# A change to a kernel

A Trainium2 kernel in raw Bass. Each change is traced through the code before it is run; then its result is given, and at the end why.

## The inputs

From the reference program:

~~~python
D_MODEL = 2048
BATCH = 1
SEQ = 256
DEPTH = 1
CHUNK = 64
Q_BLOCK = 128
FOX_HEADS = 8
FOX_HEAD_DIM = 128
DIFF_HEADS = 8
DIFF_QK_DIM = 64
DIFF_HEAD_DIM = 2 * DIFF_QK_DIM
ROPE_DIM = DIFF_QK_DIM // 4
ROPE_THETA = 500000.0
D_FF = 5504
CONV_WIDTH = 3
EPS = 1e-6
NEG_INF = -1e30
FOX_W = FOX_HEADS * FOX_HEAD_DIM
DIFF_W = DIFF_HEADS * DIFF_HEAD_DIM
MIX_W = FOX_W + DIFF_W
IN_COLS = 3 * FOX_W + FOX_HEADS + 3 * DIFF_W
kernel_name = "hybrid_fox_diffattn_convffn"
_drawn_inputs = setup_inputs
def setup_inputs(seed: int = 0) -> dict:
    key = jax.random.key(seed)
    ks = jax.random.split(key, 20)
    f32 = jnp.float32
    nrm = lambda k, shape, s: jax.random.normal(k, shape, f32) * s
    gain = lambda k, shape: 1.0 + 0.02 * jax.random.normal(k, shape, f32)
    return {
        "x": jax.random.normal(ks[0], (BATCH, SEQ, D_MODEL), f32),
        "norm1_g": gain(ks[1], (DEPTH, D_MODEL)),
        "w_in": nrm(ks[2], (DEPTH, D_MODEL, IN_COLS), D_MODEL ** -0.5),
        "b_forget": 3.0 + 0.5 * jax.random.normal(ks[3], (DEPTH, FOX_HEADS), f32),
        "fox_q_g": gain(ks[4], (DEPTH, FOX_HEAD_DIM)),
        "fox_k_g": gain(ks[5], (DEPTH, FOX_HEAD_DIM)),
        "diff_q_g": gain(ks[6], (DEPTH, DIFF_QK_DIM)),
        "diff_k_g": gain(ks[7], (DEPTH, DIFF_QK_DIM)),
        "lam_q1": nrm(ks[8], (DEPTH, DIFF_QK_DIM), 0.1),
        "lam_k1": nrm(ks[9], (DEPTH, DIFF_QK_DIM), 0.1),
        "lam_q2": nrm(ks[10], (DEPTH, DIFF_QK_DIM), 0.1),
        "lam_k2": nrm(ks[11], (DEPTH, DIFF_QK_DIM), 0.1),
        "diff_subln_g": gain(ks[12], (DEPTH, DIFF_HEAD_DIM)),
        "w_out": nrm(ks[13], (DEPTH, MIX_W, D_MODEL), MIX_W ** -0.5),
        "norm2_g": gain(ks[14], (DEPTH, D_MODEL)),
        "w_up": nrm(ks[15], (DEPTH, D_MODEL, 2 * D_FF), D_MODEL ** -0.5),
        "conv_w": nrm(ks[16], (DEPTH, CONV_WIDTH, 2 * D_FF), CONV_WIDTH ** -0.5),
        "conv_b": nrm(ks[17], (DEPTH, 2 * D_FF), 0.02),
        "w_down": nrm(ks[18], (DEPTH, D_FF, D_MODEL), D_FF ** -0.5),
    }
def setup_inputs(seed=0):
    import zlib
    import numpy as np
    out = dict(_drawn_inputs(seed))
    spreads = {}
    factors = {'norm1_g': 2.754,
     'fox_q_g': 8.0,
     'fox_k_g': 8.0,
     'diff_q_g': 4.749,
     'diff_k_g': 5.14,
     'lam_k1': 8.0,
     'lam_q2': 8.0,
     'diff_subln_g': 5.8,
     'norm2_g': 4.179,
     'conv_b': 4.385}
    for name, (base, spread) in spreads.items():
        noise = np.random.default_rng([zlib.crc32(name.encode()), seed]).standard_normal(out[name].shape)
        drawn = base * np.exp(spread * noise) if base else spread * noise
        out[name] = __import__('jax').numpy.asarray(drawn.astype(out[name].dtype))
    for name, factor in factors.items():
        out[name] = (out[name] * factor).astype(out[name].dtype)
    return out
~~~

## The kernel

This version passes the check below. Parts that the changes do not touch are left out, as marked.

~~~python
from contextlib import ExitStack
import numpy as np
import concourse.bass as bass
from concourse import mybir
F32 = mybir.dt.float32
F32R = mybir.dt.float32r
ALU = mybir.AluOpType
ACT = mybir.ActivationFunctionType
AX_X = mybir.AxisListType.X
P = 128
S, D, F = 256, 2048, 5504
H = 8
# ... lines 13 to 72 left out
def hybrid_layer_kernel(nc, xT_d, xtok_d, w0_d, win_d, wrest_d, const_d, row_d, vec_d, out_d):
# ... lines 74 to 76 left out
    with ExitStack() as ctx:
# ... lines 78 to 82 left out
        raw = sb("raw", RING * PW)
# ... lines 84 to 196 left out
        t_added, t_hi, t_lo, t_used = sem("t_added"), sem("t_hi"), sem("t_lo"), sem("t_used")
        s_added, s_hi, s_lo = sem("s_added"), sem("s_hi"), sem("s_lo")
# ... lines 199 to 237 left out
        def x1_block(o, m, blk, at=0, n=BLOCK):
# ... lines 239 to 248 left out
        def fresh(d):
            return d - FT not in KEPT
        def a_order():
            return [d for o in range(2) for d in SEVEN[o] if fresh(d)]
        def a_count(d):
            return a_order().index(d if fresh(d) else d - FT)
# ... lines 255 to 402 left out
        def _(pe):
# ... lines 404 to 622 left out
            def seven_pieces(d, o):
# ... lines 624 to 648 left out
                pe.wait_ge(s_lo, a_count(d) + 1)
                product(own[0][1], a_sum(3), b(1, 1))
                pe.wait_ge(t_lo, 2 * n + 1)
                product(shared_bank(o, 2), a_sum(0), b_sum(0), first, last)
                product(shared_bank(o, 3), a_sum(2), b_sum(1), first, last)
                pe.wait_ge(t_lo, 2 * n + 2)
# ... lines 655 to 687 left out
        def _(act):
# ... lines 689 to 1079 left out
            def down_split(s):
                d = s + 4
                split_hi(DOWN0 + d, d % RING, (DOWN0 + d) // RING + 1, PW if seven(d) is None else BLOCK)
                act_hi(d, d % FT, d % RING)
                if seven(d - 1) is not None:
                    if fresh(d - 1):
# ... lines 1086 to 1096 left out
        def _(dve):
# ... lines 1098 to 1133 left out
            def norm_apply(f, p, kind, v=None):
                n = 4 if kind == "fox" else 8
                w = 2 * M * HD // n
                v = p if v is None else v
# ... lines 1138 to 1253 left out
            def before_split(f, kind, b, at, trail=False, p_blocks=False):
                if b == at["scores"]:
                    row_maxima(f, kind)
                if b == at["scores"] + 1:
                    normalise(f, kind)
                    if p_blocks and at is not BLOCK_AT:
# ... lines 1260 to 1317 left out
            def frame(f, p, kind, next_kind, at=None, trail=False, last=False, forget=False, turn=False, spill=False,
                      p_blocks=True):
                for b in range(8):
# ... lines 1321 to 1323 left out
                    if b == 7:
                        norm_stats(f + 1, next_kind)
                        if p_blocks and at is BLOCK_AT:
# ... lines 1327 to 1470 left out
                dve.transpose(utT[:, at], ut[:, at]).then_inc(u_turned, 1)
            def conv_taps(pb, t, gate, par, tiles):
                i, c = pb * BATCH + t, 0 if gate else 4
                y, y1, n = conv_half(y1_t, t % 2, gate), conv_half(y2_t, t % 2, gate), t if gate else tiles + t
                dve.wait_ge(g_y2 if gate else v_y2, i + 1)
                dve.scalar_tensor_tensor(out=y1, in0=pre_conv(par, n, 1), scalar=tile(conv, i, 1, 8, c + 1),
                                         in1=y1, op0=ALU.mult, op1=ALU.add).then_inc(g_y1 if gate else v_y1, 1)
                dve.wait_ge(g_y1 if gate else v_y1, i + 1)
                if gate and not (isinstance(i, int) and i < 2):
                    dve.wait_ge(g_silu, i - 1)
                dve.scalar_tensor_tensor(out=y, in0=pre_conv(par, n, 0), scalar=tile(conv, i, 1, 8, c),
                                         in1=y1, op0=ALU.mult, op1=ALU.add).then_inc(g_y if gate else v_y, 1)
            def gate_times_value(pb, t):
                i = pb * BATCH + t
                dve.wait_ge(v_y, i + 1)
                dve.wait_ge(g_silu, i + 1)
                dve.tensor_tensor(tile(a_all, i), silu_t[:, t % 2 * S:(t % 2 + 1) * S], conv_half(y1_t, t % 2, False),
                                  ALU.mult).then_inc(a_done, 1)
            def up_steps(pb, s, par, tiles=BATCH):
                if s in (1, 2):
                    turn_up(pb, s - 1, tiles * P)
                if s >= 10:
                    conv_taps(pb, (s - 10) // 2, s % 2 == 0, par, tiles)
                if s in (13, 14):
                    gate_times_value(pb, s - 13)
            def late_steps(pb, s, par):
                if s in (0, 3):
                    conv_taps(pb, 3, s == 0, par, BATCH)
                if s in (4, 5):
                    gate_times_value(pb, s - 2)
            def tail_steps(f):
                if f in (9, 10):
                    turn_up(FULL, f - 9, LW)
                for j in range(3):
                    if f - j in CONV_TAIL:
                        pb, t, tiles = CONV_TAIL[f - j]
                        if j < 2:
                            conv_taps(pb, t, j == 0, pb % 2, tiles)
                        else:
                            gate_times_value(pb, t)
            def act_lo(d, kt, s):
                dve.wait_ge(a_hi, d + 1)
                ast = a_s[:, s * 2 * S:(s + 1) * 2 * S]
                dve.tensor_tensor(part(ast, 1), by_half(tile(a_all, kt)), part(f32(ast), 0), ALU.subtract).then_inc(a_lo, 1)
            def up_batch(nb, par, post=True, spill=True, ahead=UW, last=False):
                for s in range(KT):
                    if not post and s == 1:
                        x1_add(OUT_BLOCKS - 1)
                    split_lo(nb * KT + (UP0 + s + 4), s % RING, 2 * (ahead if s >= 12 else LW if last else UW))
                    if not post and s < 9:
                        x1_steps(OUT_BLOCKS - 2 + (s > 0), (s + 7) % 8)
                    if last and s >= 12:
                        act_lo(s - 12, s - 12, s % RING)
                    if spill:
                        late_steps(nb - 2, s, par)
                    if last and s in (1, 2):
                        turn_up(FULL - 1, s - 1, UW)
                    elif post and not last:
                        up_steps(nb - 1, s, 1 - par)
                    if not post and s == 8:
                        pads = uT[:].rearrange("p (n q) -> p n q", q=UB)[:, :, 0:2]
                        dve.wait_ge(piece_used, UP0)
                        dve.memset(pads, 0.0).then_inc(pad_set, 1)
                    if not post and s == 13:
                        dve.wait_ge(x1sq_done, M * OUT_BLOCKS)
                        dve.tensor_reduce(r2n[:], x1sum[:].rearrange("p (b m) -> p m b", m=M), AX_X, ALU.add).then_inc(x1sum_done, 1)
                        dve.wait_ge(x1sum_done, 1)
                        dve.tensor_scalar(r2_ms[:], r2n[:], 1.0 / D, EPS, ALU.mult, ALU.add).then_inc(r2_in, 1)
                        newton(r2[:], r2_ms[:], r2g[:], r2n[:], r2_guess, 1, r2_sq, r2_half, r2_ready)
            dve.wait_ge(conv_landed, 16)
            up_batch(0, 0, post=False, spill=False)
            dve.wait_ge(pad_set, 1)
            up_batch(1, 1, spill=False)
            up_batch(2, 0)
            with dve.Fori(1, 4) as i:
                up_batch(i * 2 + 1, 1)
                up_batch(i * 2 + 2, 0)
            up_batch(FULL - 1, 1, ahead=LW)
            up_batch(FULL, 0, last=True)
            def a_sums(d):
# ... lines 1551 to 1556 stand in the diff
                dve.tensor_tensor(s_raw(2), down_a(kt, 0), down_a(kt, 1), ALU.subtract).then_inc(s_added, 1)
                dve.wait_ge(s_added, 4 * n + 1)
                dve.tensor_tensor(s_raw(1), s_raw(0), down_a(kt, 0), ALU.subtract).then_inc(s_added, 1)
            def a_last_sum(d):
                n, kt = a_count(d), d % FT
                dve.wait_ge(s_added, 4 * n + 3)
                dve.tensor_tensor(s_raw(3), down_a(kt + 1, 0), s_raw(1), ALU.subtract).then_inc(s_added, 1)
            def first_sums(d):
                n, s = seven(d), d % RING
# ... lines 1566 to 1571 stand in the diff
            def second_sum(d):
                n, s = seven(d), d % RING
                dve.wait_ge(t_added, 3 * n + 1)
                dve.tensor_tensor(t_raw(2), slot(raw, s + 1, BLOCK, BLOCK), t_raw(0), ALU.subtract).then_inc(t_added, 1)
            def third_sum(d):
                n, s = seven(d), d % RING
                dve.wait_ge(t_added, 3 * n + 2)
                dve.tensor_tensor(t_raw(3), slot(raw, s + 1, BLOCK), t_raw(2), ALU.subtract).then_inc(t_added, 1)
            def sums_lo(n, first):
                dve.wait_ge(t_hi, 2 * n + (1 if first else 2))
                c = 0 if first else 2 * BLOCK
                dve.tensor_tensor(sums_lo_t[:, c:c + 2 * BLOCK], t_raw(c // BLOCK, 2),
                                  f32(sums_hi_t[:, c:c + 2 * BLOCK]), ALU.subtract).then_inc(t_lo, 1)
            def a_sums_lo(d):
                dve.wait_ge(s_hi, a_count(d) + 1)
                dve.tensor_tensor(a_sum_low(d), s_raw(0, 4), f32(a_sum_high(d)),
                                  ALU.subtract).then_inc(s_lo, 1)
            def down_split(s):
                d = s + 4
# ... lines 1591 to 1596 stand in the diff
                act_lo(d, d % FT, d % RING)
                if at is not None:
                    third_sum(d)
                if behind is not None:
# ... lines 1601 to 1611 stand in the diff
                m6, m5, m7 = [bank(shared_bank(o, i)) for i in (1, 2, 3)]
                if step == 0:
                    dve.wait_ge(m1_taken, 1 + count // 3)
                    dve.tensor_tensor(t_raw(1), m6, t_raw(0), ALU.add).then_inc(m_added, 1)
                    dve.tensor_tensor(x1[0][0], x1[0][0], t_raw(0), ALU.add).then_inc(x1_seven, 1)
                if step == 1:
                    dve.wait_ge(m_added, count + 1)
                    dve.tensor_tensor(t_raw(2), m5, t_raw(1), ALU.add).then_inc(m_added, 1)
                    dve.tensor_tensor(t_raw(3), m7, t_raw(1), ALU.add).then_inc(m_added, 1)
                if step == 2:
                    dve.wait_ge(m_added, count + 2)
                    dve.tensor_tensor(x1[0][1], x1[0][1], t_raw(2), ALU.add).then_inc(x1_seven, 1)
                    dve.tensor_tensor(x1[1][1], x1[1][1], t_raw(2), ALU.add).then_inc(x1_seven, 1)
                if step == 3:
                    dve.wait_ge(m_added, count + 3)
                    dve.tensor_tensor(x1[1][0], x1[1][0], t_raw(3), ALU.add).then_inc(x1_seven, 1)
                    dve.wait_ge(x1_seven, done + 3)
                    dve.tensor_tensor(x1[1][1], m7, x1[1][1], ALU.add).then_inc(x1_seven, 1)
            def add_x1(o, blocks):
                if SEVEN[o]:
                    dve.wait_ge(x1_seven, 5 * (o and bool(SEVEN[0])) + 5)
                for n, (m, blk) in blocks:
                    if n < 3 + o:
                        dve.wait_ge(tile_summed, 3 * o + n + 1)
                    else:
                        dve.wait_ge(piece_used, DOWN0 + FT)
                    x1 = x1_block(o, m, blk)
                    dve.tensor_tensor(x1, bank(down_bank(o, m, blk)), x1, ALU.add).then_inc(o_done, 1)
                if o == 1:
                    dve.wait_ge(piece_used, ALL_PIECES)
                    dve.wait_ge(o_done, 8)
                    x1 = x1_block(o, *BLOCKS[3], HALF, HALF)
                    dve.tensor_tensor(x1, bank(down_bank(0, 0, 0), 0, HALF), x1, ALU.add).then_inc(o_done, 1)
            numbered = list(enumerate(BLOCKS))
            for s in range(DOWN_PIECES - 4):
                down_split(s)
                if s < 40:
                    tail_steps(s)
                if ADD_AT <= s < ADD_AT + 2:
                    add_x1(0, numbered[2 * (s - ADD_AT):2 * (s - ADD_AT) + 2])
                for o in range(2):
                    if SEVEN[o] and 0 <= s - SEVEN[o][-1] - 3 < 4:
                        add_seven(o, s - SEVEN[o][-1] - 3)
            for s in range(DOWN_PIECES - 4, SEVEN[1][-1] + 7):
                add_seven(1, s - SEVEN[1][-1] - 3)
            add_x1(1, numbered)
        @block.gpsimd
        def _(pool):
            def gain_tables():
                for m in range(M):
                    at = m * TW // M
                    table = trig[:, at:at + TW // M].rearrange("p (n a d) -> p n a d", n=4, a=2)
                    angles = const[:, C_TRIG + m * 4 * ROPE_HALF:C_TRIG + (m + 1) * 4 * ROPE_HALF]
                    angles = angles.rearrange("p (a d) -> p a d", a=2).unsqueeze(1).to_broadcast([P, 4, 2, 2 * ROPE_HALF])
                    gains = row[:, R_DG:R_BF].rearrange("p (n d) -> p n d", n=4)
                    last = pool.tensor_tensor(table, angles, gains.unsqueeze(2).to_broadcast([P, 4, 2, 2 * ROPE_HALF]),
                                              ALU.mult)
                last.then_inc(trig_ready, 1)
            def rotate(f, p):
                pool.wait_ge(normed, f)
                q4 = qn[:, p * 2 * M * HD:(p + 1) * 2 * M * HD].rearrange("p (n d) -> p n d", d=DQK)[:, :, 0:2 * ROPE_HALF]
                prod = rope[:, p * TW:(p + 1) * TW].rearrange("p (n a d) -> p n a d", n=8, a=2)
                table = trig[:].rearrange("p (n a d) -> p n a d", n=8, a=2)
                pool.tensor_tensor(prod, q4.unsqueeze(2).to_broadcast([P, 8, 2, 2 * ROPE_HALF]), table,
                                   ALU.mult).then_inc(rope_prod, 1)
                pool.wait_ge(rope_prod, f)
                pool.tensor_tensor(q4.rearrange("p n (a d) -> p n a d", a=2), prod[:, :, :, 0:ROPE_HALF],
                                   prod[:, :, :, ROPE_HALF:2 * ROPE_HALF], ALU.add).then_inc(rope_done, 1)
            pool.memset(const[:, C_DM + P:C_DM + 2 * P], 0.0)
            pool.memset(const[:, C_FM + P:C_FM + 2 * P], 0.0)
            pool.wait_ge(const_landed, 16)
            pool.tensor_copy(const[:, C_DM + 2 * P:C_DM + 3 * P], const[:, C_DM:C_DM + P]).then_inc(chunk_ready, 1)
            pool.wait_ge(gains_ready, 1)
            gain_tables()
            pool.wait_ge(trig_ready, 1)
            with pool.Fori(0, H // 2) as i:
                rotate(i * 2 + 1, 0)
                rotate(i * 2 + 2, 1)
            pool.wait_ge(fox_landed, 32)
            pool.tensor_copy(const[:, C_FM + 2 * P:C_FM + 3 * P], const[:, C_FM:C_FM + P])
# ... lines 1692 to 1752 left out
~~~

## The check

Each version is built for the chip and then run in the instruction-level simulator with its race detector on. The run must end, and the outputs must be finite and agree with the reference within bounds. A version can fail by a data race, a semaphore race, a deadlock, NaN or inf, wrong values, a read of memory that it has not written, or a refusal by the build. The simulator fills memory that was never written with NaN and refuses most reads of bytes that still belong to an earlier tile. The race detector takes semaphore waits and drains, with what follows from them, as order. Queue order serves between TensorE's matmuls and transposes, except in the row-tile case below; on another engine it does not order a compute instruction's write after an earlier compute instruction's read, whatever the distance. It also counts as data races, when nothing orders them, two engines on one PSUM bank and 32-partition quadrant, reads included; two matmuls from different row tiles of one tiling mode into one bank and quadrant; and two Pool instructions in which different Q7 cores both read or both write the same 16 partitions, the cores being counted from each operand's start partition. A wait on an engine's compute instruction covers its earlier compute instructions. Most reads of SBUF or PSUM bytes last written under another tensor's name are refused, padding included.

## Change 1, to the kernel above

~~~diff
--- before.py
+++ after.py
@@ -1551,6 +1551,7 @@
                 n, kt = a_count(d), d % FT
                 dve.wait_ge(a_done, kt + 2)
                 dve.wait_ge(s_hi, n)
+                dve.wait_ge(s_lo, n)
                 if n == 0:
                     dve.wait_ge(piece_used, DOWN0)
                 dve.tensor_tensor(s_raw(0), down_a(kt, 1), down_a(kt + 1, 1), ALU.add).then_inc(s_added, 1)
@@ -1566,6 +1567,7 @@
                 for k in range(2):
                     dve.wait_ge(raw_landed[s + k], ((DOWN0 + d) // RING + 1 - AHEAD // RING) * 16)
                 dve.wait_ge(t_hi, 2 * n)
+                dve.wait_ge(t_lo, 2 * n)
                 right = raw[:, s * PW:(s + 2) * PW].rearrange("p (k c) -> p k c", k=2)[:, :, BLOCK:PW]
                 left = slot(raw, s).rearrange("p (b c) -> p b c", b=2)
                 dve.tensor_tensor(t_raw(0, 2).rearrange("p (b c) -> p b c", b=2), right, left, ALU.subtract).then_inc(t_added, 1)
@@ -1591,6 +1593,8 @@
                 before, at, behind, trail = [seven(c) for c in (d + 1, d, d - 1, d - 2)]
                 if trail is not None:
                     sums_lo(trail, False)
+                if at is not None:
+                    first_sums(d)
                 split_lo(DOWN0 + d, d % RING, PW if at is None else BLOCK)
                 if at is not None:
                     second_sum(d)
@@ -1601,11 +1605,9 @@
                     if fresh(d - 1):
                         a_sums_lo(d - 1)
                     sums_lo(behind, True)
-                if before is not None:
-                    if fresh(d + 1):
-                        a_sums(d + 1)
-                        a_last_sum(d + 1)
-                    first_sums(d + 1)
+                if before is not None and fresh(d + 1):
+                    a_sums(d + 1)
+                    a_last_sum(d + 1)
             def add_seven(o, step):
                 count, x1 = 3 * (o and bool(SEVEN[0])), [[x1_block(o, m, blk) for blk in range(2)] for m in range(M)]
                 done = 5 * (o and bool(SEVEN[0]))
~~~

### Trace

1. Hunks in order.
 - `a_sums` gains `dve.wait_ge(s_lo, n)` before the write of `s_raw(0)`.
 - `first_sums` gains `dve.wait_ge(t_lo, 2 * n)` before the write of `t_raw(0, 2)`.
 - `down_split` on the Vector queue gains `first_sums(d)` after `sums_lo(trail, False)` and before `split_lo(DOWN0 + d, ...)`.
 - The tail of `down_split` loses `first_sums(d + 1)`; `a_sums` and `a_last_sum` stay for fresh d + 1. No shape or index formula changes.

2. Can the `s_lo` wait be unmet forever? `s_lo` rises once per `a_sums_lo`, called at step d for a fresh d - 1. Each seven item covers slots s and s + 1, so items are at least two pieces apart. Take fresh items at 6 and 8, counts 0 and 1. Step 7 runs `a_sums_lo(6)`, giving `s_lo` = 1, and then `a_sums(8)`, which waits for 1. For n = 0 the wait is for 0. For the k-th item, k earlier low sums stand ahead on the queue. Each needs `s_hi`, whose producer precedes item k. The wait is met.

3. Can the `t_lo` wait be unmet? `sums_lo(n, True)` comes at step d + 1 and `sums_lo(n, False)` at the start of step d + 2. With items n = 0 at 6 and n = 1 at 8: step 7 gives `t_lo` = 1; step 8 first runs `sums_lo(0, False)`, giving 2, and then `first_sums(8)` waits for 2. In the old place, step 7, that wait would have seen only 1 and stuck; the move removes this. At the last item m, 2m increments are likewise ahead of it. Non-fresh items still run `sums_lo(behind, True)`, which stands outside the `fresh` test, so the count stays right.

4. Does the later `first_sums` close a cycle with ScalarE? Its queue at step d issues `split_hi(DOWN0 + d, ...)` and `act_hi(d, ...)` before the `seven(d - 1)` work. Vector step d needs the first two for `split_lo` and `act_lo`. The sums of item d - 1 are issued at Vector step d - 1, which needs only ScalarE's earlier steps. `first_sums(d)` waits for `t_hi` of 2n, already demanded by `sums_lo` of item n - 1 with 2(n - 1) + 2. The rest of ScalarE's block, lines 1086 to 1096, is left out.

5. Are the raw slots still intact? The read covers slots s and s + 1, pieces d and d + 1. Old order: `first_sums(d)` at the end of step d - 1, then `split_lo(d)`. New order: `first_sums(d)`, then `split_lo(d)`, with only the trailing low sum crossed. A refill gated on the split of d covers the earlier read on that queue. Slot s + 1 is split at step d + 1, after all three sums. The DMA side is not printed.

6. Could `split_lo(d)` overwrite raw in place, now directly behind the read? Its body is left out. `third_sum(d)` reads the left half of slot s + 1, and `split_lo(d + 1)` follows one step later with no Vector wait printed between them that covers it. That pattern is unchanged in the checked version and fits a split that only reads raw. No printed line shows a write there.

7. Are the rewrites of `t_raw` ordered? `first_sums` writes parts 0 and 1, read by `sums_lo(.., True)`; `second_sum` writes part 2, read by `sums_lo(.., False)`. The Trainium skill says the drain between Vector operations is not a fence, so a wait is needed. The `t_lo` wait of 2n covers both readers. `second_sum` then waits for `t_added` at 3n + 1, met by the moved instruction, and `third_sum` for 3n + 2. Both remain after it in the same step.

8. Does `add_seven(0, ..)` collide? It uses `t_raw` over four steps, after `down_split` in each. Moving `first_sums` later only gives those steps more room; step 3's wait of `count + 3` on `m_added` covers the reads of parts 0 and 1. `second_sum`'s `t_added` wait covers everything ahead of `first_sums`, the reads of parts 2 and 3 included.

9. First trip: s = 0 gives d = 4. Old code could serve only items from 5 up, the moved `first_sums` from 4 up, so none is lost. At n = 0 `piece_used` ≥ `DOWN0` in `a_sums` still precedes `first_sums`. The last step reaches d = `DOWN_PIECES - 1`, so no item is skipped.

10. The weighing: no certain fault appears. The riskiest access is the moved write of `t_raw(0, 2)`, closed by `dve.wait_ge(t_lo, 2 * n)` after `sums_lo(trail, False)`. The residual risk lies in the unseen split and ScalarE lines. The forecast is a pass.

Verdict before the run: it passes the check (chance of passing: 90 in 100).

### Result

The version passed the check. It also gave the right result on a Trainium2 chip.

## Why change 1 passed

A near version failed with a data race:

~~~text
RaceCondition: Single-core race (core 0)
WRITE(raw) without proper synchronization with prior op READ(raw) which is DVE instruction #1058, but this WRITE is only synchronized with DVE instructions through #1057. The current op is SDMA packets on HWDGE queue of SP (qSPDynamicHW) engines 0,1,2,3,4,5,6,7,8,9,10,11,12,13,14,15 (#480 on engine 0).
Prior Instruction I-10522 : DVE TensorTensor wait:S[t_hi]>=0 out=[dt.float32@sums_t_set:[[2048, 128], [1, 1024]]] in=[dt.float32@raw_set+2560:[[4096, 128], [1024, 2], [1, 512]], dt.float32@raw_set+2048:[[4096, 128], [1, 1024]]] op=AluOpType.subtract  update:S[t_added]++1
[cut]
~~~

From that version to this one:

~~~diff
--- before.py
+++ after.py
@@ -1552,4 +1552,5 @@
                 dve.wait_ge(a_done, kt + 2)
                 dve.wait_ge(s_hi, n)
+                dve.wait_ge(s_lo, n)
                 if n == 0:
                     dve.wait_ge(piece_used, DOWN0)
@@ -1567,4 +1568,5 @@
                     dve.wait_ge(raw_landed[s + k], ((DOWN0 + d) // RING + 1 - AHEAD // RING) * 16)
                 dve.wait_ge(t_hi, 2 * n)
+                dve.wait_ge(t_lo, 2 * n)
                 right = raw[:, s * PW:(s + 2) * PW].rearrange("p (k c) -> p k c", k=2)[:, :, BLOCK:PW]
                 left = slot(raw, s).rearrange("p (b c) -> p b c", b=2)
@@ -1592,7 +1594,8 @@
                 if trail is not None:
                     sums_lo(trail, False)
+                if at is not None:
+                    first_sums(d)
                 split_lo(DOWN0 + d, d % RING, PW if at is None else BLOCK)
                 if at is not None:
-                    first_sums(d)
                     second_sum(d)
                 act_lo(d, d % FT, d % RING)
~~~

The easiest break was the refill of `raw`. `first_sums(d)` reads slots s and s + 1. After the move it still stands before `split_lo(DOWN0 + d, ...)` on the Vector queue. By the check's rule, a wait on an engine's compute instruction covers its earlier compute instructions, so a refill gated on that split also covers the read.

The near version issued `first_sums(d)` after the split. Its message names the pair: SP's DMA write to `raw` was ordered only through DVE #1057, while the read was #1058. The inputs at `raw_set+2560` and `raw_set+2048` and the wait `t_hi` >= 0 identify `first_sums` with n = 0. Instruction #1057 is likely `split_lo`; the DMA's own wait is not printed. The original kernel was protected by the same order, with `first_sums(d + 1)` ending the previous step.

The new `dve.wait_ge(t_lo, 2 * n)` orders the rewrite of `t_raw` after both low-sum readers. It can be met because the previous item's `sums_lo(trail, False)` runs first. The `s_lo` and `t_lo` waits are absent from the near version too, but its message does not test them.

The trace in hindsight. The forecast was right. Step 5 decided it: the read stays ahead of the split. One phrase there is false: "with only the trailing low sum crossed". The loop calls between two `down_split` calls, `tail_steps`, `add_x1` and `add_seven`, stand between the old place and the new as well; step 8 takes up `add_seven`. Step 7's waits and counts hold, but the page it cites speaks of a read after a write; the need for a wait before rewriting after a read comes from the check's rule. Steps 4, 5 and 6 rested on left-out lines (ScalarE's block, the DMA side, the split's body), and step 2 used assumed items at 6 and 8. The pass settles these doubts for the simulator; the chip run gave the right result.

To carry over. When a read of a ring slot is moved, check that it stays ahead of the instruction whose completion releases that slot, and that each new wait on the engine's own increments has them already ahead of it on the queue.
